# Software-pipelined, hand-ordered issue of the Strassen-style FFN products and the down projection

A Trainium2 kernel in Tile, reviewed for correctness before it was run.

## The reference

~~~python
import jax, jax.numpy as jnp
from jax import lax
import numpy as np
D_MODEL = 1024
BATCH = 1
SEQ = 1024
DEPTH = 1
N_META = 16
HEAD_DIM = 64
MIX_WIDTH = D_MODEL
W_A = MIX_WIDTH // 2
W_B = MIX_WIDTH - W_A
N_HEADS_A = W_A // HEAD_DIM
N_HEADS_B = W_B // HEAD_DIM
CONV_A_WIDTH = 3
CONV_B_WIDTH = 31
IN_PROJ_WIDTH = 3 * W_A + 2 * W_B
D_FF = ((8 * D_MODEL // 3 + 255) // 256) * 256
RMS_EPS = 1e-6
LN_EPS = 1e-5
kernel_name = "hybrid_shortconv_conformer_block"
def rms_norm(x, g):
    xf = x.astype(jnp.float32)
    y = xf * lax.rsqrt(jnp.mean(xf * xf, axis=-1, keepdims=True) + RMS_EPS)
    return (y * g.astype(jnp.float32)).astype(x.dtype)
def layer_norm(x, g, b):
    xf = x.astype(jnp.float32)
    mu = jnp.mean(xf, axis=-1, keepdims=True)
    var = jnp.mean(jnp.square(xf - mu), axis=-1, keepdims=True)
    y = (xf - mu) * lax.rsqrt(var + LN_EPS)
    return (y * g.astype(jnp.float32) + b.astype(jnp.float32)).astype(x.dtype)
def causal_depthwise_conv(u, w):
    k = w.shape[0]
    return lax.conv_general_dilated(
        u, w[:, None, :].astype(u.dtype),
        window_strides=(1,), padding=[(k - 1, 0)],
        dimension_numbers=("NWC", "WIO", "NWC"),
        feature_group_count=u.shape[-1])
def mixer(xn, w_in, conv_a_w, conv_b_w, conv_b_bias, ln_b_gain, ln_b_bias, w_out):
    h = jnp.einsum("btd,de->bte", xn, w_in)
    b_gate, c_gate, h_a, glu_val, glu_gate = jnp.split(
        h, [W_A, 2 * W_A, 3 * W_A, 3 * W_A + W_B], axis=-1)
    y_a = b_gate * causal_depthwise_conv(c_gate * h_a, conv_a_w)
    g = glu_val * jax.nn.sigmoid(glu_gate)
    z = causal_depthwise_conv(g, conv_b_w) + conv_b_bias.astype(g.dtype)
    y_b = jax.nn.silu(layer_norm(z, ln_b_gain, ln_b_bias))
    y = jnp.concatenate([y_a, y_b], axis=-1)
    return jnp.einsum("bte,ed->btd", y, w_out)
def swiglu(xn, w_gate, w_up, w_down):
    a = jnp.einsum("btd,df->btf", xn, w_gate)
    u = jnp.einsum("btd,df->btf", xn, w_up)
    return jnp.einsum("btf,fd->btd", jax.nn.silu(a) * u, w_down)
def setup_inputs(seed: int = 0) -> dict:
    key = jax.random.key(seed)
    ks = jax.random.split(key, 20)
    f32 = jnp.float32
    def nrm(k, shape, scale):
        return jax.random.normal(k, shape, f32) * scale
    def gain(k, n):
        return jnp.ones((DEPTH, n), f32) + 0.05 * jax.random.normal(k, (DEPTH, n), f32)
    return {
        "x": jax.random.normal(ks[0], (BATCH, SEQ, D_MODEL), f32),
        "meta_tokens": nrm(ks[1], (N_META, D_MODEL), 1.0),
        "pre_mix_norm": gain(ks[2], D_MODEL),
        "w_in": nrm(ks[3], (DEPTH, D_MODEL, IN_PROJ_WIDTH), D_MODEL ** -0.5),
        "conv_a_w": nrm(ks[4], (DEPTH, CONV_A_WIDTH, W_A), CONV_A_WIDTH ** -0.5),
        "conv_b_w": nrm(ks[5], (DEPTH, CONV_B_WIDTH, W_B), CONV_B_WIDTH ** -0.5),
        "conv_b_bias": nrm(ks[6], (DEPTH, W_B), 0.02),
        "ln_b_gain": gain(ks[7], W_B),
        "ln_b_bias": nrm(ks[8], (DEPTH, W_B), 0.02),
        "w_out": nrm(ks[9], (DEPTH, MIX_WIDTH, D_MODEL), MIX_WIDTH ** -0.5),
        "post_mix_norm": gain(ks[10], D_MODEL),
        "pre_ffn_norm": gain(ks[11], D_MODEL),
        "w_gate": nrm(ks[12], (DEPTH, D_MODEL, D_FF), D_MODEL ** -0.5),
        "w_up": nrm(ks[13], (DEPTH, D_MODEL, D_FF), D_MODEL ** -0.5),
        "w_down": nrm(ks[14], (DEPTH, D_FF, D_MODEL), D_FF ** -0.5),
        "post_ffn_norm": gain(ks[15], D_MODEL),
    }
def reference(x, meta_tokens, pre_mix_norm, w_in, conv_a_w, conv_b_w, conv_b_bias,
              ln_b_gain, ln_b_bias, w_out, post_mix_norm, pre_ffn_norm,
              w_gate, w_up, w_down, post_ffn_norm):
    b = x.shape[0]
    meta = jnp.broadcast_to(meta_tokens[None].astype(x.dtype), (b, N_META, x.shape[-1]))
    h = jnp.concatenate([meta, x], axis=1)
    for l in range(DEPTH):
        mix = mixer(rms_norm(h, pre_mix_norm[l]), w_in[l], conv_a_w[l], conv_b_w[l],
                    conv_b_bias[l], ln_b_gain[l], ln_b_bias[l], w_out[l])
        h = h + rms_norm(mix, post_mix_norm[l])
        ff = swiglu(rms_norm(h, pre_ffn_norm[l]), w_gate[l], w_up[l], w_down[l])
        h = h + rms_norm(ff, post_ffn_norm[l])
    return h[:, N_META:, :]
_drawn_inputs = setup_inputs
def setup_inputs(seed=0):
    import zlib
    import numpy as np
    out = dict(_drawn_inputs(seed))
    spreads = {}
    factors = {'conv_b_bias': 3.372, 'ln_b_bias': 6.503}
    for name, (base, spread) in spreads.items():
        noise = np.random.default_rng([zlib.crc32(name.encode()), seed]).standard_normal(out[name].shape)
        drawn = base * np.exp(spread * noise) if base else spread * noise
        out[name] = __import__('jax').numpy.asarray(drawn.astype(out[name].dtype))
    for name, factor in factors.items():
        out[name] = (out[name] * factor).astype(out[name].dtype)
    return out
~~~

## The kernel before

This version passed the check below.

~~~python
from contextlib import ExitStack
import concourse.bass as bass
import concourse.tile as tile
from concourse import mybir
from concourse.masks import make_identity
from concourse._compat import with_exitstack
F32 = mybir.dt.float32
F32R = mybir.dt.float32r
I32 = mybir.dt.int32
AF = mybir.ActivationFunctionType
ALU = mybir.AluOpType
PSUM = bass.MemoryType.PSUM
P = 128
D = 1024
SEQ = 1024
META = 16
PAD = 4
TT = PAD + META + SEQ
T3 = TT // 3
CA = 3
CB = 31
TC = SEQ + CA - 1
C3 = TC // 3
G0 = CB - 1 - META - PAD
DFF = 2816
KD = D // P
NF = DFF // P
NP = NF // 2
HALF = SEQ // 2
RMS_EPS = 1e-6
LN_EPS = 1e-5
MAGIC = 1597463007.0
RSCALE = -1.0 / 8192.0
LOW = 2000
HEAD = (1, 6, 7, 7)
O_MIX = 0
O_CA = O_MIX + KD
O_CB = O_CA + 4 * CA
O_CBB = O_CB + 4 * CB
O_LG = O_CBB + 4
O_LB = O_LG + 4
NPAR = O_LB + 4
@with_exitstack
def hybrid_block(ctx: ExitStack, tc: tile.TileContext, xT, x, w_in, w_out, w_gate, w_up, w_down, par, g_post, g_ffn, g_out, out):
    nc = tc.nc
    const = ctx.enter_context(tc.tile_pool(name="const", bufs=1))
    dram = ctx.enter_context(tc.tile_pool(name="dram", bufs=1, space=bass.MemoryType.DRAM))
    wp = ctx.enter_context(tc.tile_pool(name="wp", bufs=3))
    xg = ctx.enter_context(tc.tile_pool(name="xg", bufs=8))
    sm = ctx.enter_context(tc.tile_pool(name="sm", bufs=2))
    tp = ctx.enter_context(tc.tile_pool(name="tp", bufs=5))
    pa = ExitStack()
    aux = pa.enter_context(tc.tile_pool(name="aux", bufs=2, space=PSUM))
    ident = const.tile([P, P], F32, name="ident")
    make_identity(nc, ident)
    pw = aux.tile([P, 512], F32, tag="a", name="warm")
    for i in range(12):
        nc.tensor.matmul(pw[:, :P], ident, ident, start=True, stop=True)
    ones = const.tile([P, P], F32, name="ones")
    nc.vector.memset(ones, 1.0 / 512.0)
    pr = const.tile([P, NPAR], F32, name="pr")
    def big(name, dt=F32R, pool=None):
        return (pool or xg).tile([P, 2 * TT if pool is None else 4 * HALF], dt, tag="x", name=name)
    def blocks(t):
        return t[:, : 4 * HALF].rearrange("p (a b) -> p a b", a=4)
    def load_unit(src, name):
        ws = wp.tile([P, D], F32, tag="ws", name=f"ws_{name}", bufs=3)
        nc.sync.dma_start(ws, src)
        return ws
    def split_unit(ws, name, eng=None):
        wh = wp.tile([P, D], F32R, tag="wh", name=f"wh_{name}")
        wl = wp.tile([P, D], F32R, tag="wl", name=f"wl_{name}")
        nc.scalar.copy(wh, ws)
        (eng or nc.gpsimd).tensor_tensor(wl, ws, wh.bitcast(F32), op=ALU.subtract)
        return wh, wl
    def unit(src, name, eng=None):
        return split_unit(load_unit(src, name), name, eng)
    def mm3(o, lh, ll, rh, rl, start, stop, again=False):
        nc.tensor.matmul(o, lh, rh, start=start, stop=False, skip_group_check=again)
        nc.tensor.matmul(o, lh, rl, start=False, stop=False, skip_group_check=again)
        nc.tensor.matmul(o, ll, rh, start=False, stop=stop, skip_group_check=again)
    def rsqrt_n(ss, inv_n, eps, n, name, more=None):
        v = sm.tile([P, 16], F32, tag="v", name=f"v_{name}")
        b = sm.tile([P, 16], I32, tag="b", name=f"b_{name}")
        s = sm.tile([P, 16], F32, tag="s", name=f"s_{name}")
        t = sm.tile([P, 16], F32, tag="tt", name=f"t_{name}")
        v, b, s, t = v[:, :n], b[:, :n], s[:, :n], t[:, :n]
        nc.vector.tensor_scalar(v, ss, inv_n, eps, op0=ALU.mult, op1=ALU.add)
        if more is not None:
            nc.vector.tensor_scalar(v, more, inv_n, v, op0=ALU.mult, op1=ALU.add)
        nc.vector.tensor_scalar(b, v.bitcast(I32), 1, None, op0=ALU.logical_shift_right)
        nc.vector.tensor_scalar(s.bitcast(I32), b, -1.0, MAGIC, op0=ALU.mult, op1=ALU.add)
        for k in (3.0, 12.0, 768.0):
            if n == 1:
                nc.vector.tensor_scalar(t, s, v, s, op0=ALU.mult, op1=ALU.mult)
            else:
                nc.vector.tensor_tensor(t, s, s, op=ALU.mult)
                nc.vector.tensor_tensor(t, t, v, op=ALU.mult)
            nc.vector.scalar_tensor_tensor(s, t, k, s, op0=ALU.subtract, op1=ALU.mult)
        return s
    p1 = ExitStack()
    ya = ExitStack()
    yap = ya.enter_context(tc.tile_pool(name="yap", bufs=8, side="right"))
    gp = p1.enter_context(tc.tile_pool(name="gp", bufs=4))
    ct = p1.enter_context(tc.tile_pool(name="ct", bufs=2))
    ps1 = p1.enter_context(tc.tile_pool(name="ps1", bufs=2, space=PSUM))
    def units_in(m):
        return w_in[m]
    M_B, M_C, M_H, M_V, M_G = 0, 4, 8, 12, 16
    nc.scalar.dma_start(pr, par)
    xhb = [big(f"xh{j}").rearrange("p (a b) -> p a b", a=2) for j in range(4)]
    xlb = [big(f"xl{j}").rearrange("p (a b) -> p a b", a=2) for j in range(4)]
    for t in xhb + xlb:
        nc.gpsimd.memset(t[:, :, :PAD].bitcast(F32), 0.0)
    xh = [xhb[k // 2][:, k % 2, :] for k in range(KD)]
    xl = [xlb[k // 2][:, k % 2, :] for k in range(KD)]
    def load_x(k):
        t = tp.tile([P, TT], F32, tag="t", name=f"xs{k}")[:, PAD:]
        nc.sync.dma_start(t, xT[k])
        return t
    w0 = {}
    for n in ("g0", "v0"):
        w0[n] = [wp.tile([P, D], dt, tag=tag, name=f"{tag}_in_{n}", bufs=3) for dt, tag in ((F32, "ws"), (F32R, "wh"), (F32R, "wl"))]
    def load_w0(n, m, c):
        nc.sync.dma_start(w0[n][0][:, c], units_in(m)[:, c])
    def split_w0(n, c):
        ws, wh, wl = w0[n]
        nc.scalar.copy(wh[:, c], ws[:, c])
        nc.vector.tensor_tensor(wl[:, c], ws[:, c], wh[:, c].bitcast(F32), op=ALU.subtract)
    sa = [gp.tile([P, G0 + TT], F32, tag="g", name=f"sa{j}")[:, G0 + PAD :] for j in range(2)]
    def split_x(k):
        h, l, t = xh[k][:, PAD:], xl[k][:, PAD:], xs[k]
        g = pr[:, O_MIX + k : O_MIX + k + 1]
        nc.scalar.activation(h, t, AF.Copy, scale=g)
        nc.vector.scalar_tensor_tensor(l, t, g, h.bitcast(F32), op0=ALU.mult, op1=ALU.subtract)
    def square_x(k):
        t = xs[k]
        if k < 2:
            nc.scalar.activation(sa[k], t, AF.Square)
        else:
            nc.scalar.activation(t, t, AF.Square)
            j = int(k in (3, 5))
            (nc.vector, nc.gpsimd)[j].tensor_tensor(sa[j], sa[j], t, op=ALU.add)
    xs = {}
    cut = [slice(0, 2 * P), slice(2 * P, D)]
    for j in range(2):
        load_w0("g0", M_G, cut[j])
        xs[j] = load_x(j)
        load_w0("v0", M_V, cut[j])
    for k in range(2, KD):
        xs[k] = load_x(k)
    for j in range(2):
        split_w0("g0", cut[j])
        split_x(j)
        split_w0("v0", cut[j])
    for k in range(KD):
        if k >= 2:
            split_x(k)
        square_x(k)
    wg0, wv0 = w0["g0"][1:], w0["v0"][1:]
    pg0 = ps1.tile([P, 3, 512], F32, tag="p", name="p_g0")
    pv0 = ps1.tile([P, 3, 512], F32, tag="p", name="p_v0")
    def mm_k(p, w, k, t0, n, parts):
        ks = slice(k * P, (k + 1) * P)
        for j in range(parts):
            ts_ = slice(t0 + j * n, t0 + (j + 1) * n)
            mm3(p[:, j, :n], w[0][:, ks], w[1][:, ks], xh[k][:, ts_], xl[k][:, ts_], k == 0, k == KD - 1)
    for k in range(KD):
        mm_k(pg0, wg0, k, 0, T3, 3)
        mm_k(pv0, wv0, k, 0, T3, 3)
    NT = SEQ // P
    ss = aux.tile([P, 512], F32, tag="a", name="ss_x")
    nc.vector.tensor_tensor(sa[0], sa[0], sa[1], op=ALU.add)
    for i in range(NT + 1):
        c = slice(META + i * P, META + (i + 1) * P) if i < NT else slice(0, META)
        nc.tensor.matmul(ss[: c.stop - c.start, i : i + 1], sa[0][:, c], ones[:, :1], start=True, stop=True)
    sx = sm.tile([P, 16], F32, tag="sx", name="sx")
    nc.gpsimd.memset(sx, 1.0)
    nc.vector.tensor_copy(sx[:, :NT], ss[:, :NT])
    nc.vector.tensor_copy(sx[:META, NT : NT + 1], ss[:META, NT : NT + 1])
    rx = rsqrt_n(sx[:, : NT + 1], 512.0 / D, RMS_EPS, NT + 1, "x")
    rB = gp.tile([P, TT], F32, tag="rB", name="rB", bufs=1)
    nc.gpsimd.memset(rB[:, :PAD], 0.0)
    for i0, i1 in ((NT, NT + 1), (0, 4), (4, 8)):
        pb = aux.tile([P, 512], F32, tag="a", name=f"pb_x{i0}")
        for i in range(i0, i1):
            n = P if i < NT else META
            nc.tensor.transpose(pb[:, (i - i0) * P : (i - i0) * P + n], rx[:n, i : i + 1].broadcast_to([n, P]), ident[:n, :n])
        n = META if i0 == NT else 512
        o = PAD if i0 == NT else PAD + META + i0 * P
        nc.scalar.activation(rB[:, o : o + n], pb[:, :n], AF.Copy, scale=RSCALE)
    r2 = gp.tile([P, TT], F32, tag="r2", name="r2", bufs=1)
    nc.gpsimd.tensor_tensor(r2, rB, rB, op=ALU.mult)
    rB3 = rB.rearrange("p (a b) -> p a b", a=3)
    gpad = []
    def glu(a, pgt, pvt, first):
        sg = tp.tile([P, TT], F32, tag="t", name=f"sg{a}")
        sg3 = sg.rearrange("p (a b) -> p a b", a=3)
        if first:
            nc.scalar.copy(sg3, pgt[:, :, :T3])
            vs = tp.tile([P, TT], F32, tag="t", name=f"vs{a}")
            nc.scalar.copy(vs.rearrange("p (a b) -> p a b", a=3), pvt()[:, :, :T3])
            nc.vector.tensor_tensor(sg, sg, rB, op=ALU.mult)
        else:
            nc.vector.tensor_tensor(sg3, pgt[:, :, :T3], rB3, op=ALU.mult)
        nc.scalar.activation(sg, sg, AF.Sigmoid)
        nc.gpsimd.tensor_tensor(sg, sg, rB, op=ALU.mult)
        gt = gp.tile([P, G0 + TT], F32, tag="g", name=f"g{a}")
        nc.gpsimd.memset(gt[:, :G0], 0.0)
        if first:
            nc.vector.tensor_tensor(gt[:, G0:], vs, sg, op=ALU.mult)
        else:
            nc.vector.tensor_tensor(gt[:, G0:].rearrange("p (a b) -> p a b", a=3), pvt()[:, :, :T3], sg3, op=ALU.mult)
        gpad.append(gt)
    z = [gp.tile([P, SEQ], F32, tag="z", name=f"z{a}") for a in range(4)]
    wb = lambda a, j: pr[:, O_CB + a * CB + j : O_CB + a * CB + j + 1]
    def conv_head(a):
        nc.scalar.activation(z[a], gpad[a][:, 0:SEQ], AF.Identity, scale=wb(a, 0), bias=pr[:, O_CBB + a : O_CBB + a + 1])
        for j in range(1, HEAD[a]):
            t = ct.tile([P, SEQ], F32, tag="ct", name=f"ct{a}{j}")
            nc.scalar.activation(t, gpad[a][:, j : j + SEQ], AF.Copy, scale=wb(a, j))
            nc.gpsimd.tensor_tensor(z[a], z[a], t, op=ALU.add)
    def conv_tail(pieces, psum=True):
        if psum:
            acc = [aux.tile([P, 512], F32, tag="a", name=f"acc{a}{hf}") for a, hf in pieces]
        else:
            acc = [z[a][:, hf * HALF : (hf + 1) * HALF] for a, hf in pieces]
        first = min(HEAD[a] for a, hf in pieces)
        for j in range(first, CB):
            for (a, hf), p in zip(pieces, acc):
                if j < HEAD[a]:
                    continue
                o = z[a][:, hf * HALF : (hf + 1) * HALF]
                s = gpad[a][:, hf * HALF + j : hf * HALF + j + HALF]
                nc.vector.scalar_tensor_tensor(o if j == CB - 1 else p, s, wb(a, j), o if j == HEAD[a] else p, op0=ALU.mult, op1=ALU.add)
    yh, yl = [None] * 8, [None] * 8
    yb = {}
    def chunk_sum(t, src):
        nc.vector.tensor_tensor(t, src(0), src(1), op=ALU.add)
        nc.vector.tensor_tensor(t, t, src(2), op=ALU.add)
        nc.vector.tensor_tensor(t, t, src(3), op=ALU.add)
        return t
    def spread(col, name):
        pb = aux.tile([P, 512], F32, tag="a", name=f"pb_{name}")
        for i in range(4):
            nc.tensor.transpose(pb[:, i * P : (i + 1) * P], col[:, i : i + 1].broadcast_to([P, P]), ident)
        return pb
    def layer_norm(hf):
        hs = slice(hf * HALF, (hf + 1) * HALF)
        zs = chunk_sum(ct.tile([P, SEQ], F32, tag="ct", name=f"zs{hf}")[:, :HALF], lambda a: z[a][:, hs])
        pm = aux.tile([P, 512], F32, tag="a", name=f"pm{hf}")
        nc.tensor.matmul(pm, ones, zs, start=True, stop=True)
        sq = [ct.tile([P, SEQ], F32, tag="ct", name=f"sq{hf}{i}") for i in range(2)]
        for a in range(4):
            nc.vector.tensor_tensor(z[a][:, hs], z[a][:, hs], pm, op=ALU.subtract)
            nc.scalar.activation(sq[a // 2][:, (a % 2) * HALF : (a % 2 + 1) * HALF], z[a][:, hs], AF.Square)
        vs = chunk_sum(sq[0][:, :HALF], lambda a: sq[a // 2][:, (a % 2) * HALF : (a % 2 + 1) * HALF])
        pst = aux.tile([P, 512], F32, tag="a", name=f"pst{hf}")
        for i in range(4):
            nc.tensor.matmul(pst[:, i : i + 1], vs[:, i * P : (i + 1) * P], ones[:, :1], start=True, stop=True)
        var = sm.tile([P, 16], F32, tag="var", name=f"var{hf}")
        nc.vector.tensor_copy(var[:, :4], pst[:, :4])
        r = rsqrt_n(var[:, :4], 1.0, LN_EPS, 4, f"ln{hf}")
        pv = spread(r, f"r{hf}")
        for a in range(4):
            if yh[4 + a] is None:
                if a % 2 == 0:
                    for j in "hl":
                        yb[j] = big(f"yb{j}{a}")[:, : 2 * SEQ].rearrange("p (a b) -> p a b", a=2)
                yh[4 + a] = yb["h"][:, a % 2, :]
                yl[4 + a] = yb["l"][:, a % 2, :]
            zz = z[a][:, hs]
            nc.vector.scalar_tensor_tensor(zz, zz, RSCALE, pv, op0=ALU.mult, op1=ALU.mult)
            nc.scalar.activation(zz, zz, AF.Silu, scale=pr[:, O_LG + a : O_LG + a + 1], bias=pr[:, O_LB + a : O_LB + a + 1])
            nc.scalar.copy(yh[4 + a][:, hs], zz)
            nc.vector.tensor_tensor(yl[4 + a][:, hs], zz, yh[4 + a][:, hs].bitcast(F32), op=ALU.subtract)
    def later():
        return tc.high_priority(offset=-LOW)
    glu(0, pg0, lambda: pv0, True)
    with later():
        conv_head(0)
    def proj(m, name, t0, n, parts):
        w = unit(units_in(m), name)
        p = ps1.tile([P, 3, 512], F32, tag="p", name=f"p_{name}")
        for k in range(KD):
            mm_k(p, w, k, t0, n, parts)
        return p
    def background(a):
        with later():
            conv_head(a)
            if a == 1:
                conv_tail([(0, 0), (0, 1)])
            elif a == 2:
                conv_tail([(1, 0), (2, 0)])
            elif a == 3:
                conv_tail([(3, 0), (1, 1)])
    for a in range(1, 4):
        pgt = proj(M_G + a, f"in_g{a}", 0, T3, 3)
        glu(a, pgt, lambda: proj(M_V + a, f"in_v{a}", 0, T3, 3), False)
        background(a)
    T0 = PAD + META
    rC = r2[:, T0 - CA + 1 :]
    rS = rB[:, T0:]
    for a in range(4):
        pc = proj(M_C + a, f"in_c{a}", T0 - CA + 1, C3, 3)
        cs = tp.tile([P, TT], F32, tag="t", name=f"cs{a}")[:, :TC]
        cs3 = cs.rearrange("p (a b) -> p a b", a=3)
        nc.scalar.copy(cs3, pc[:, :, :C3])
        nc.gpsimd.tensor_tensor(cs, cs, rC, op=ALU.mult)
        ph = proj(M_H + a, f"in_h{a}", T0 - CA + 1, C3, 3)
        nc.vector.tensor_tensor(cs3, ph[:, :, :C3], cs3, op=ALU.mult)
        wa = lambda j: pr[:, O_CA + a * CA + j : O_CA + a * CA + j + 1]
        cv = tp.tile([P, TT], F32, tag="t", name=f"cv{a}")[:, :SEQ]
        nc.scalar.activation(cv, cs[:, 0:SEQ], AF.Copy, scale=wa(0))
        for j in range(1, CA):
            u = tp.tile([P, TT], F32, tag="t", name=f"u{a}{j}")[:, :SEQ]
            nc.scalar.activation(u, cs[:, j : j + SEQ], AF.Copy, scale=wa(j))
            nc.gpsimd.tensor_tensor(cv, cv, u, op=ALU.add)
        nc.gpsimd.tensor_tensor(cv, cv, rS, op=ALU.mult)
        pb = proj(M_B + a, f"in_b{a}", T0, HALF, 2)
        cv2 = cv.rearrange("p (a b) -> p a b", a=2)
        nc.vector.tensor_tensor(cv2, pb[:, 0:2, :], cv2, op=ALU.mult)
        h = yap.tile([P, SEQ], F32R, tag="y", name=f"yh{a}")
        l = yap.tile([P, SEQ], F32R, tag="y", name=f"yl{a}")
        nc.scalar.copy(h, cv)
        nc.vector.tensor_tensor(l, cv, h.bitcast(F32), op=ALU.subtract)
        yh[a], yl[a] = h, l
        if a == 1:
            layer_norm(0)
            with later():
                conv_tail([(2, 1), (3, 1)], psum=False)
    gB = {}
    for name, src in (("post", g_post), ("ffn", g_ffn)):
        t = tp.tile([P, TT], F32, tag="t", name=f"gB_{name}")[:, :D]
        nc.scalar.dma_start(t, src.broadcast_to([P, D]))
        nc.scalar.mul(t, t, RSCALE)
        gB[name] = t
    layer_norm(1)
    p1.close()
    bp = ctx.enter_context(tc.tile_pool(name="bp", bufs=2))
    p2 = ExitStack()
    hp = p2.enter_context(tc.tile_pool(name="hp", bufs=4))
    ps2 = pa.enter_context(tc.tile_pool(name="ps2", bufs=6, space=PSUM))
    jp = ya.enter_context(tc.tile_pool(name="jp", bufs=2))
    hd = [dram.tile([P, D], F32, tag=f"hd{i}", name=f"hd{i}") for i in range(KD)]
    def leave_psum(i, p):
        jk = jp.tile([P, D], F32, tag="jk", name=f"jk{i}")
        s1 = sm.tile([P, 16], F32, tag="s1", name=f"s1_{i}", bufs=3)
        for q in range(2):
            d = slice(q * 512, (q + 1) * 512)
            sq = jp.tile([P, 512], F32, tag="sq", name=f"sq{i}{q}")
            nc.scalar.activation(sq, p[q], AF.Square, accum_out=s1[:, q : q + 1])
            nc.vector.tensor_tensor(jk[:, d], p[q], gB["post"][:, d], op=ALU.mult)
        return jk, s1
    def post_mix(i, jk, s1):
        h = hp.tile([P, D], F32, tag="h", name=f"h{i}")
        nc.sync.dma_start(h, x[i * P : (i + 1) * P, :])
        r1 = rsqrt_n(s1[:, 0:1], 1.0 / D, RMS_EPS, 1, f"pm{i}", s1[:, 1:2])
        nc.vector.scalar_tensor_tensor(h, jk, r1, h, op0=ALU.mult, op1=ALU.add)
        nc.sync.dma_start(hd[i], h)
        return h
    raw = {}
    def ffn_norm(i, h):
        n = tp.tile([P, TT], F32, tag="t", name=f"hn{i}")[:, :D]
        s2 = sm.tile([P, 16], F32, tag="s2", name=f"s2_{i}")
        nc.scalar.activation(n, h, AF.Square, accum_out=s2[:, 0:1])
        r2 = rsqrt_n(s2[:, 0:1], 1.0 / D, RMS_EPS, 1, f"pf{i}")
        nc.vector.scalar_tensor_tensor(n, h, r2, gB["ffn"], op0=ALU.mult, op1=ALU.mult)
        c = slice((i % 4) * P, (i % 4 + 1) * P)
        for q in range(2):
            pt = aux.tile([P, 512], F32, tag="a", name=f"pt{i}_{q}")
            for k in range(4):
                nc.tensor.transpose(pt[:, k * P : (k + 1) * P], n[:, (4 * q + k) * P : (4 * q + k + 1) * P], ident)
            p4 = pt.rearrange("p (a b) -> p a b", a=4)
            nc.scalar.copy(raw[q, i // 4][:, :, c], p4)
            if (q, i // 4) == (0, 0):
                nc.vector.tensor_copy(B11[0][:, :, c], p4)
                nc.vector.tensor_tensor(B11[1][:, :, c], p4, B11[0][:, :, c].bitcast(F32), op=ALU.subtract)
    B11 = [blocks(big(f"B11{j}", pool=bp)) for j in "hl"]
    for q, t in ((0, 0), (1, 1), (0, 1), (1, 0)):
        raw[q, t] = blocks(big(f"raw{q}{t}", F32))
    for grp in ((0, 1, 2), (3, 4, 5), (6, 7)):
        pm = {i: [ps2.tile([P, 512], F32, tag="p", name=f"po{i}{q}") for q in range(2)] for i in grp}
        for k in range(KD):
            w = unit(w_out[k], f"o{grp[0]}_{k}")
            for i in grp:
                c = slice(i * P, (i + 1) * P)
                for q in range(2):
                    d = slice(q * 512, (q + 1) * 512)
                    mm3(pm[i][q], yh[k][:, c], yl[k][:, c], w[0][:, d], w[1][:, d], k == 0, k == KD - 1)
        left = {i: leave_psum(i, pm[i]) for i in grp}
        for i in grp:
            ffn_norm(i, post_mix(i, *left[i]))
    ya.close()
    p2.close()
    pa.close()
    rp = ctx.enter_context(tc.tile_pool(name="rp", bufs=5, side="right", reuse_waits="tile"))
    st = ctx.enter_context(tc.tile_pool(name="st", bufs=13, reuse_waits="tile"))
    psf = ctx.enter_context(tc.tile_pool(name="psf", bufs=8, space=PSUM, reuse_waits="tile"))
    def bank(name):
        return psf.tile([P, 512], F32, tag="p", name=name)
    def piece(name):
        return st.tile([P, 512], F32, tag="s", name=name)
    def add(o, a, b, eng=None):
        (eng or nc.vector).tensor_tensor(o, a, b, op=ALU.add)
    def sub(o, a, b, eng=None):
        (eng or nc.vector).tensor_tensor(o, a, b, op=ALU.subtract)
    def mul(o, a, b, eng=None):
        (eng or nc.vector).tensor_tensor(o, a, b, op=ALU.mult)
    n_ops = [0]
    def operand(src, name):
        t = wp.tile([P, 2, 512], F32R, tag=("wh", "wl")[n_ops[0] % 2], name=f"op_{name}")
        n_ops[0] += 1
        nc.scalar.copy(t[:, 0, :], src)
        sub(t[:, 1, :], src, t[:, 0, :].bitcast(F32))
        return t
    def split_big(src, name, pools):
        o = [blocks(big(f"{name}{j}", pool=p)) for j, p in zip("hl", pools)]
        for h in range(2):
            s = slice(2 * h, 2 * h + 2)
            nc.scalar.copy(o[0][:, s, :], src[:, s, :])
            sub(o[1][:, s, :], src[:, s, :], o[0][:, s, :].bitcast(F32))
        return o
    def halves(f, o, a, b):
        for h in range(2):
            s = slice(2 * h, 2 * h + 2)
            f(o[:, s, :], a[:, s, :], b[:, s, :])
    X = {1: B11}
    r11, r21, r12, r22 = raw[0, 0], raw[1, 0], raw[0, 1], raw[1, 1]
    X[2] = split_big(r21, "B21", (None, None))
    halves(sub, r11, r12, r11)
    X[5] = split_big(r11, "T1", (None, None))
    halves(sub, r11, r22, r11)
    X[6] = split_big(r11, "T2", (rp, rp))
    X[3] = split_big(r22, "B22", (rp, rp))
    halves(sub, r12, r22, r12)
    halves(sub, r21, r21, r11)
    X[7] = split_big(r12, "T3", (None, None))
    X[4] = split_big(r21, "T4", (None, rp))
    names = ("A11", "A12", "A22", "S1", "S2", "S3", "S4")
    gd = {n: [dram.tile([P, 512], F32, tag=f"gd{n}_{j}", name=f"gd{n}_{j}") for j in range(NP)] for n in names}
    class Pair:
        def __init__(self, j):
            self.j, self.w, self.pb, self.v = j, [], {}, {}
            for m, src in enumerate((w_gate, w_up)):
                u = []
                for i in range(2):
                    if (m + i) % 2:
                        t = tp.tile([P, TT], F32, tag="t", name=f"u{j}{m}{i}")[:, :D]
                    else:
                        t = wp.tile([P, D], F32, tag="ws", name=f"u{j}{m}{i}")
                    nc.sync.dma_start(t, src[i * NP + j])
                    u.append(t)
                self.w.append((u[0][:, :512], u[0][:, 512:], u[1][:, :512], u[1][:, 512:]))
        def a_side(self, n, m):
            a11, a12, a21, a22 = self.w[m]
            if n == 1:
                s = a11
            elif n == 6:
                s1 = self.v["S1", m] = piece(f"S1{self.j}{m}")
                add(s1, a21, a22)
                sub(a21, a11, a21)
                sub(a11, s1, a11)
                s = a11
            elif n == 2:
                s = a12
            elif n == 5:
                s = self.v["S1", m]
            elif n == 7:
                s = a21
            elif n == 3:
                sub(a12, a12, a11)
                s = a12
            else:
                s = a22
            return operand(s, f"{n}_{self.j}{m}")
        def product(self, n):
            ops = [self.a_side(n, m) for m in range(2)]
            where = {1: "x1", 2: "x1", 6: "y1", 5: "y2", 7: "x2", 4: "x2", 3: "y3"}[n]
            for m in range(2):
                if n not in (2, 4):
                    self.pb[where, m] = bank(f"{where}{self.j}{m}")
                p = self.pb[where, m]
                for k in range(4):
                    ks = slice(k * P, (k + 1) * P)
                    mm3(p, ops[m][:, 0, ks], ops[m][:, 1, ks], X[n][0][:, k, :], X[n][1][:, k, :], n not in (2, 4) and k == 0, k == 3, n in (2, 4))
            for m in range(2):
                self.leave(n, m, self.pb[where, m])
        def leave(self, n, m, p):
            v, j = self.v, self.j
            if n == 1:
                v["U2", m] = piece(f"U2{j}{m}")
                nc.scalar.copy(v["U2", m], p)
            elif n == 6:
                add(v["U2", m], p, v["U2", m])
            elif n == 2:
                if m == 0:
                    v["G11"] = piece(f"G11{j}")
                    nc.scalar.activation(v["G11"], p, AF.Silu)
                else:
                    mul(v["G11"], p, v["G11"])
                    self.store("A11", v["G11"])
            elif n == 5:
                v["U4", m] = piece(f"U4{j}{m}")
                add(v["U4", m], p, v["U2", m])
            elif n == 7:
                v["C22", m] = piece(f"C22{j}{m}")
                add(v["C22", m], p, v["U4", m])
                self.glu("C22", m)
            elif n == 3:
                add(v["U4", m], p, v["U4", m])
                self.glu("U4", m)
            else:
                add(v["U2", m], p, v["U2", m])
                self.glu("U2", m)
                if m == 1:
                    self.sums()
        def glu(self, c, m):
            v = self.v
            if m == 0:
                nc.scalar.activation(v[c, 0], v[c, 0], AF.Silu)
            else:
                mul(v[c, 0], v[c, 0], v[c, 1], nc.gpsimd)
        def store(self, name, t):
            nc.sync.dma_start(gd[name][self.j], t)
        def sums(self):
            v = self.v
            g11, g12, g21, g22 = v["G11"], v["U2", 0], v["U4", 0], v["C22", 0]
            self.store("A12", g12)
            self.store("A22", g22)
            s1 = piece(f"GS1{self.j}")
            add(s1, g21, g22, nc.gpsimd)
            self.store("S1", s1)
            sub(g21, g11, g21, nc.gpsimd)
            self.store("S3", g21)
            s2 = piece(f"GS2{self.j}")
            sub(s2, s1, g11, nc.gpsimd)
            self.store("S2", s2)
            s4 = piece(f"GS4{self.j}")
            sub(s4, g12, s2, nc.gpsimd)
            self.store("S4", s4)
    first = [Pair(0), Pair(1)]
    for n in (1, 2):
        for q in first:
            q.product(n)
    for q in first:
        for n in (6, 5, 7, 3, 4):
            q.product(n)
    for j in range(2, NP):
        q = Pair(j)
        for n in (1, 6, 2, 5, 7, 3, 4):
            q.product(n)
    gO = tp.tile([P, TT], F32, tag="t", name="gB_out")[:, :D]
    nc.scalar.dma_start(gO, g_out.broadcast_to([P, D]))
    nc.scalar.mul(gO, gO, RSCALE)
    wd = []
    for j in range(NP):
        t = big(f"wd{j}", F32, {0: bp, 1: bp, 2: rp, 3: rp, 10: rp}.get(j))[:, : 2 * D].rearrange("p (a b) -> p a b", a=4)
        nc.sync.dma_start(t, w_down[j].rearrange("p a (b c) -> p (a b) c", b=2))
        wd.append([t[:, i, :] for i in range(4)])
    sp = [[sm.tile([P, 16], F32, tag="sp", name=f"sp{i}", bufs=8)] for i in range(8)]
    hold = {n: blocks(big(n, F32, p)) for n, p in (("E1", rp), ("E5", rp), ("D11", None), ("D22", None))}
    E1, E5, D11, D22 = (hold[n] for n in ("E1", "E5", "D11", "D22"))
    QX = [bank(f"qx{i}") for i in range(4)]
    QY = [bank(f"qy{i}") for i in range(4)]
    def squares(i, dh, src):
        jk = piece(f"jo{i}{dh}")
        nc.scalar.activation(jk, src, AF.Square, accum_out=sp[i][0][:, dh : dh + 1])
    def write(ti, parts):
        s = sp[ti][0]
        h = tp.tile([P, TT], F32, tag="t", name=f"hr{ti}")[:, :D]
        nc.sync.dma_start(h, hd[ti])
        r = rsqrt_n(s[:, 0:1], 1.0 / D, RMS_EPS, 1, f"out{ti}", s[:, 1:2])
        for q, y in enumerate(parts):
            dq = slice(q * 512, (q + 1) * 512)
            if q == 1:
                nc.scalar.activation(y, y, AF.Copy, scale=r)
                add(y, y, h[:, dq], nc.gpsimd)
            else:
                nc.vector.scalar_tensor_tensor(y, y, r, h[:, dq], op0=ALU.mult, op1=ALU.add)
            nc.sync.dma_start(out[ti * P : (ti + 1) * P, dq], y)
    def down(n, an, bside, banks, begin, leave):
        late = []
        for j in range(NP):
            a = piece(f"a{n}_{j}")
            nc.sync.dma_start(a, gd[an][j])
            oa = operand(a, f"da{n}_{j}")
            ob = operand(bside(j), f"db{n}_{j}")
            late.append((j, oa, ob))
            if j >= NP - 2:
                continue
            for i in range(4):
                c = slice(i * P, (i + 1) * P)
                mm3(banks[i], oa[:, 0, c], oa[:, 1, c], ob[:, 0, :], ob[:, 1, :], begin and j == 0, False, not begin)
        for i in range(4):
            c = slice(i * P, (i + 1) * P)
            for j, oa, ob in late[-2:]:
                mm3(banks[i], oa[:, 0, c], oa[:, 1, c], ob[:, 0, :], ob[:, 1, :], False, j == NP - 1, not begin)
            leave(i, banks[i])
    g0, g1 = gO[:, :512], gO[:, 512:]
    def in_place(f, o, a, b):
        def made(j):
            f(wd[j][o], wd[j][a], wd[j][b])
            return wd[j][o]
        return made
    def leave5(i, p):
        nc.scalar.copy(E5[:, i, :], p)
    def leave1(i, p):
        nc.scalar.copy(E1[:, i, :], p)
    def leave2(i, p):
        squares(i, 0, p)
        mul(D11[:, i, :], p, g0)
    def leave6(i, p):
        add(E1[:, i, :], p, E1[:, i, :])
        sub(E5[:, i, :], E1[:, i, :], E5[:, i, :], nc.gpsimd)
    def leave7(i, p):
        t = D22[:, i, :]
        add(t, p, E1[:, i, :])
        squares(4 + i, 1, t)
        mul(t, t, g1, nc.gpsimd)
    def leave3(i, p):
        t = E1[:, i, :]
        add(t, p, t)
        squares(i, 1, t)
        mul(t, t, g1, nc.gpsimd)
        write(i, (D11[:, i, :], t))
    def leave4(i, p):
        t = E5[:, i, :]
        add(t, p, t)
        squares(4 + i, 0, t)
        mul(t, t, g0)
        write(4 + i, (t, D22[:, i, :]))
    down(1, "A11", lambda j: wd[j][0], QX, True, leave1)
    down(5, "S1", in_place(sub, 0, 1, 0), QY, True, leave5)
    down(2, "A12", lambda j: wd[j][2], QX, False, leave2)
    down(6, "S2", in_place(sub, 0, 3, 0), QY, False, leave6)
    down(7, "S3", in_place(sub, 1, 3, 1), QX, True, leave7)
    down(3, "S4", lambda j: wd[j][3], QY, True, leave3)
    down(4, "A22", in_place(sub, 2, 2, 0), QX, False, leave4)
_OUT = (1, SEQ, D)
def kernel(**inputs):
    import numpy as np
    import concourse.bacc as bacc
    from concourse.bass_utils import run_bass_kernel_spmd
    a = {k: np.asarray(v) for k, v in inputs.items()}
    def cols(v, n):
        v = v.reshape(-1, n, P)
        return np.transpose(v, (2, 1, 0)).reshape(P, -1)
    x = a["x"][0]
    tokens = np.concatenate([a["meta_tokens"], x], axis=0)
    par = np.concatenate(
        [
            cols(a["pre_mix_norm"], KD),
            cols(a["conv_a_w"][0], 4),
            cols(a["conv_b_w"][0], 4),
            cols(a["conv_b_bias"], 4),
            cols(a["ln_b_gain"], 4),
            cols(a["ln_b_bias"], 4),
        ],
        axis=1,
    )
    def units(w, n):
        return w.reshape(KD, P, n, P).transpose(2, 1, 0, 3).reshape(n, P, D)
    arrays = {
        "xT": np.ascontiguousarray(tokens.T).reshape(KD, P, META + SEQ),
        "x_tok": x,
        "w_in_u": units(a["w_in"][0], 20),
        "w_out_u": a["w_out"][0].reshape(KD, P, D),
        "w_gate_u": units(a["w_gate"][0], NF),
        "w_up_u": units(a["w_up"][0], NF),
        "w_down_u": a["w_down"][0].reshape(2, NP, P, D).transpose(1, 2, 0, 3),
        "par": par,
        "g_post": a["post_mix_norm"],
        "g_ffn": a["pre_ffn_norm"],
        "g_out": a["post_ffn_norm"],
    }
    arrays = {k: np.ascontiguousarray(v) for k, v in arrays.items()}
    nc = bacc.Bacc("TRN2", target_bir_lowering=False, num_devices=1)
    args = [nc.dram_tensor(k, v.shape, mybir.dt.from_np(v.dtype), kind="ExternalInput").ap() for k, v in arrays.items()]
    args.append(nc.dram_tensor("out", (SEQ, D), F32, kind="ExternalOutput").ap())
    with tile.TileContext(nc, schedule_with_timeline_sim=True) as tc:
        hybrid_block(tc, *args)
    r = run_bass_kernel_spmd(nc, [arrays], core_ids=[0])
    return r.results[0]["out"].reshape(_OUT)
~~~

## The change

The FFN half of the kernel is put under `tc.manual_schedule()` so that its instructions keep the written order. Operand splits are issued two products ahead of their matmuls, and each PSUM evacuation is issued one product behind. The next weight pair is requested about one pair early. The down projection becomes a flat `work` list with loads six steps ahead and operand splits two steps ahead, so that the TensorEngine always has prepared work.

~~~diff
--- before.py
+++ after.py
@@ -473,20 +473,18 @@
                 s = a12
             else:
                 s = a22
             return operand(s, f"{n}_{self.j}{m}")
-        def product(self, n):
-            ops = [self.a_side(n, m) for m in range(2)]
+        def product(self, n, ops):
             where = {1: "x1", 2: "x1", 6: "y1", 5: "y2", 7: "x2", 4: "x2", 3: "y3"}[n]
             for m in range(2):
                 if n not in (2, 4):
                     self.pb[where, m] = bank(f"{where}{self.j}{m}")
                 p = self.pb[where, m]
                 for k in range(4):
                     ks = slice(k * P, (k + 1) * P)
                     mm3(p, ops[m][:, 0, ks], ops[m][:, 1, ks], X[n][0][:, k, :], X[n][1][:, k, :], n not in (2, 4) and k == 0, k == 3, n in (2, 4))
-            for m in range(2):
-                self.leave(n, m, self.pb[where, m])
+            return lambda: [self.leave(n, m, self.pb[where, m]) for m in range(2)]
         def leave(self, n, m, p):
             v, j = self.v, self.j
             if n == 1:
                 v["U2", m] = piece(f"U2{j}{m}")
@@ -538,19 +536,31 @@
             self.store("S2", s2)
             s4 = piece(f"GS4{self.j}")
             sub(s4, g12, s2, nc.gpsimd)
             self.store("S4", s4)
-    first = [Pair(0), Pair(1)]
-    for n in (1, 2):
-        for q in first:
-            q.product(n)
-    for q in first:
-        for n in (6, 5, 7, 3, 4):
-            q.product(n)
-    for j in range(2, NP):
-        q = Pair(j)
-        for n in (1, 6, 2, 5, 7, 3, 4):
-            q.product(n)
+    order_ = ExitStack()
+    order_.enter_context(tc.manual_schedule())
+    pairs = {0: Pair(0), 1: Pair(1)}
+    order = [(j, n) for n in (1, 2) for j in range(2)] + [(j, n) for j in range(2) for n in (6, 5, 7, 3, 4)]
+    order += [(j, n) for j in range(2, NP) for n in (1, 6, 2, 5, 7, 3, 4)]
+    def a_side(s):
+        if s >= len(order):
+            return
+        j, n = order[s]
+        if n == 1 and 2 <= j + 1 < NP and j:
+            pairs[j + 1] = Pair(j + 1)
+        made[s] = [pairs[j].a_side(n, m) for m in range(2)]
+    made = {}
+    LEAD = 2
+    last = None
+    for s in range(LEAD):
+        a_side(s)
+    for s, (j, n) in enumerate(order):
+        done = pairs[j].product(n, made.pop(s))
+        if last:
+            last()
+        a_side(s + LEAD)
+        last = done
     gO = tp.tile([P, TT], F32, tag="t", name="gB_out")[:, :D]
     nc.scalar.dma_start(gO, g_out.broadcast_to([P, D]))
     nc.scalar.mul(gO, gO, RSCALE)
     wd = []
@@ -578,26 +588,47 @@
                 add(y, y, h[:, dq], nc.gpsimd)
             else:
                 nc.vector.scalar_tensor_tensor(y, y, r, h[:, dq], op0=ALU.mult, op1=ALU.add)
             nc.sync.dma_start(out[ti * P : (ti + 1) * P, dq], y)
+    work, made, loads = [], {}, {}
     def down(n, an, bside, banks, begin, leave):
-        late = []
-        for j in range(NP):
-            a = piece(f"a{n}_{j}")
-            nc.sync.dma_start(a, gd[an][j])
-            oa = operand(a, f"da{n}_{j}")
-            ob = operand(bside(j), f"db{n}_{j}")
-            late.append((j, oa, ob))
-            if j >= NP - 2:
-                continue
-            for i in range(4):
+        for j in range(NP - 2):
+            work.append([n, j, an, bside, [(banks[i], i, j, begin and j == 0, False, not begin, None) for i in range(4)]])
+        work.append([n, NP - 2, an, bside, []])
+        work.append([n, NP - 1, an, bside, [(banks[i], i, j, False, j == NP - 1, not begin, leave) for i in range(4) for j in (NP - 2, NP - 1)]])
+    def load(s):
+        if s < len(work):
+            n, j, an = work[s][:3]
+            loads[s] = piece(f"a{n}_{j}")
+            nc.sync.dma_start(loads[s], gd[an][j])
+    def sides(s):
+        if s < len(work):
+            n, j, an, bside, _ = work[s]
+            made[n, j] = operand(loads.pop(s), f"da{n}_{j}"), operand(bside(j), f"db{n}_{j}")
+    def run():
+        AHEAD = 6
+        for s in range(AHEAD):
+            load(s)
+        for s in range(LEAD):
+            sides(s)
+        last()
+        left = []
+        for s, (n, _, _, _, mms) in enumerate(work):
+            for bank_, i, j, b, e, again, leave in mms:
                 c = slice(i * P, (i + 1) * P)
-                mm3(banks[i], oa[:, 0, c], oa[:, 1, c], ob[:, 0, :], ob[:, 1, :], begin and j == 0, False, not begin)
-        for i in range(4):
-            c = slice(i * P, (i + 1) * P)
-            for j, oa, ob in late[-2:]:
-                mm3(banks[i], oa[:, 0, c], oa[:, 1, c], ob[:, 0, :], ob[:, 1, :], False, j == NP - 1, not begin)
-            leave(i, banks[i])
+                oa, ob = made[n, j]
+                mm3(bank_, oa[:, 0, c], oa[:, 1, c], ob[:, 0, :], ob[:, 1, :], b, e, again)
+                if e:
+                    left.append((leave, i, bank_))
+            load(s + AHEAD)
+            if s + LEAD < len(work):
+                sides(s + LEAD)
+            if mms and not mms[-1][4]:
+                for f, i, bank_ in left:
+                    f(i, bank_)
+                left = []
+        for f, i, bank_ in left:
+            f(i, bank_)
     g0, g1 = gO[:, :512], gO[:, 512:]
     def in_place(f, o, a, b):
         def made(j):
             f(wd[j][o], wd[j][a], wd[j][b])
@@ -636,8 +667,10 @@
     down(6, "S2", in_place(sub, 0, 3, 0), QY, False, leave6)
     down(7, "S3", in_place(sub, 1, 3, 1), QX, True, leave7)
     down(3, "S4", lambda j: wd[j][3], QY, True, leave3)
     down(4, "A22", in_place(sub, 2, 2, 0), QX, False, leave4)
+    run()
+    order_.close()
 _OUT = (1, SEQ, D)
 def kernel(**inputs):
     import numpy as np
     import concourse.bacc as bacc
~~~

## The check

The check is the build for the chip, then a run in the instruction-level simulator with its race detector on. The run must end, and the outputs must be finite and agree with the reference within bounds. The ways it can end:

A. it passes
B. a data race: two accesses to the same memory (SBUF, PSUM or DRAM) that nothing orders, a PSUM bank conflict among them
C. a semaphore race: a wait that different increments can meet, or an increment or clear that is not ordered with a wait and can change what the wait sees
D. deadlock or hang: instructions wait on each other for ever, whether the build finds the cycle, the simulator stops, or the run times out
E. NaN or inf turns up in an output or on the way
F. wrong values: finite, but they differ from the reference by more than the check allows
G. a read of memory that was never written or still holds another tile's data, or an access out of bounds
H. the build refuses the kernel: no space, an operand or instruction that the hardware rules do not allow, or a check of the builder such as low-precision accumulation
I. the chip stops the program with an error

## The review, before the run

**PSUM accumulators read late.** Products 2 and 4 add into the banks of 1 and 7, so `leave(1)` and `leave(7)` must be issued before that.
- For pairs 2 to 10 the order is 1, 6, 2, 5, 7, 3, 4. `last()` issues `leave(1)` after product 6 and `leave(7)` after product 3, both in time.
- For pairs 0 and 1 the order (0,1), (1,1), (0,2), (1,2) puts `leave(0,1)` before product (0,2) and `leave(1,1)` before (1,2).
- The returned lambda looks up `self.pb[where, m]` late, but `where` is local and the entry does not change within a pair.
- At most three two-bank groups are live, for example x1, y1, y2. That is 6 of 8 banks.

**Down projection banks.** The sequence 1, 5, 2, 6, 7, 3, 4 alternates QX and QY. `left` is flushed after the first matmuls of the next entry, which use the other four banks. `leave2` therefore precedes the `begin` of 7 on QX, and `leave6` precedes that of 3 on QY. Start, stop and `again` flags match the old code.

**Operand slots.** `wh` and `wl` have three slots each, and a product or step takes one of each.
- After `product(s)`, `a_side(s + LEAD)` reuses the slots of s-1, whose matmuls are already issued.
- The empty step NP-2 holds NP-2, NP-1 and the next entry's 0, exactly three. Step NP-1 reads both of its operands before `sides` wants another.

**Weight slots, the doubtful place.** A pair takes two `ws` (three slots) and two `t` (five slots).
- `Pair(0)` and `Pair(1)` want four `ws` at once, and `Pair(2)` is requested inside `a_side(1)`.
- Pair 1's last load waits for `a_side(0,3)`, index 7. It is first needed by `a_side(1,6)`, index 9.
- Pair 2's last load waits for `a_side(1,3)`, index 12. It is needed from index 14 on.
- In steady state Pair j+1's last load waits for `a_side(j,3)`, which is before any use of that pair.
- This is acyclic if order is kept per engine. If the manual order were one global list with slots taken along it, the fourth `ws` could never be placed and the build would report deadlock.

**Stores behind a blocked load.** `store` shares the sync queue with the Pair loads, so stores wait behind the blocked load.
- In the first window pair 0 ends with G11, U2, U4, C22, GS1, GS2, GS4 and pair 1 holds U2 twice and G11, 10 pieces. The transient peak is about 12 of 13.
- `leave(1,7)` would want a fourteenth, but by then `a_side(12)` has been issued and pair 0's stores are ahead of Pair 3's loads.
- Later windows peak near 10. No operand needed to unblock the load depends on a delayed store.

**Transition.** `run()` loads six pieces while pair 10 holds five, 11 in all. `sides(0)` and `sides(1)` free two before `last()` adds GS1, GS2, GS4. The early loads read only A11 for j = 0 to 5, stored long before. S1 and later names are loaded after `last()`. The `wd` loads wait only on issued products. `rp` holds wd2, wd3, wd10, E1, E5 (five), and `xg` holds wd4 to wd9, D11, D22 (eight).

**Values.** The in-place chains (`sub(a11, s1, a11)`, `sub(a12, a12, a11)`, `in_place`) run in the old order, since `a_side` and `sides` follow `order` and `work`. `made` is rebound only after the first loop drains, and the inner `made` in `in_place` is local. `run` reads the final `last`. The sums of squares for `write` are complete: columns from leave2 and leave3, then leave7 and leave4. The split arithmetic is untouched.

**Races.** The Trainium skill's page "PSUM — Partial Sum Buffer" says same-bank, same-quadrant access by two engines is a hardware error. The delayed evacuations remain tracked tile accesses, so generated waits still order them. The DRAM tiles `gd` and `hd` are tracked the same way.

**Least trust:** the early `Pair(j + 1)` against three `ws` slots, under the unseen semantics of `manual_schedule`.

A 0.63, B 0.02, C 0.01, D 0.25, E 0.01, F 0.02, G 0.02, H 0.03, I 0.01

Forecast: A

## The result

The version passed the check. It also gave the right result on a Trainium2 chip.

## An earlier try

An earlier version of this change produced NaN or inf:

~~~text
NonfiniteError: gdS1_10_3345 has 65536 nan elements, 100%
~~~

From that version to this one:

~~~diff
--- before.py
+++ after.py
@@ -610,6 +610,7 @@
             load(s)
         for s in range(LEAD):
             sides(s)
+        last()
         left = []
         for s, (n, _, _, _, mms) in enumerate(work):
             for bank_, i, j, b, e, again, leave in mms:
~~~

## Why

The riskiest place is the last evacuation, and the earlier try decides it. The FFN loop runs `done = pairs[j].product(n, made.pop(s))`, then `last()`, then `last = done`. Each trip after the first therefore evacuates the product before it, and the loop ends with one lambda uncalled.

`order` ends with (10, 4), so that lambda is `leave(4, m)` for pair 10. For m == 1 it calls `self.sums()`, the only place that stores A12, A22 and S1 to S4.

Without `last()` in `run()`, those six DRAM tiles of pair 10 are never written. A11 of pair 10 is stored by `leave(2)`, issued after product (10, 5). The first `down` call reads A11 and the second reads S1, so S1 of pair 10 is the first unwritten tile reached.

The error fits: `gdS1_10_3345 has 65536 nan elements, 100%`. The name carries j = 10, and 65536 is 128 × 512, a whole tile. The one added line cures it.

The line also stands early enough. S1 for j = 10 is `work` entry 21, and `load(s + AHEAD)` with `AHEAD = 6` issues it at s = 15. `last()` runs before that loop starts, so the store precedes the load in code and tile tracking orders the two.

**PSUM reuse in the FFN.** Products 2 and 4 add onto the banks of 1 and 7.
- In the steady order 1, 6, 2, 5, 7, 3, 4, `leave(1)` is issued after product 6 and `leave(7)` after product 3, each before the accumulating product.
- Had 2 followed 1 directly within one pair, the U2 copy would be issued after product 2 and would hold the sum of both products (not run).
- For pairs 0 and 1 the interleave (0,1), (1,1), (0,2), (1,2) puts one product between.

**PSUM reuse in the down projection.** `left` is flushed after the first matmuls of the next group, by `if mms and not mms[-1][4]`. Groups 1, 5, 2, 6, 7, 3, 4 alternate QX and QY, so those matmuls touch the other four banks. `leave1` still runs before group 2 adds to QX.

**Operand slots.** Each step takes one `wh` and one `wl` of three. The empty entry for j = 9 lets entries 9, 10 and the next group's first be live together, which is exactly three. Entry 10 issues both of their matmul sets before `sides` asks for another. A `LEAD` of 3 would ask for a fourth while three were unread (not run).

**Weight slots.** `Pair(0)` and `Pair(1)` ask for four `ws` tiles of three.
- In code order the waiter, Pair 1's last load, comes first. The holder is Pair 0's first `ws` tile, whose final reads are in `a_side` for (0, 3), index 7.
- The waiting load fills a21 and a22 of `w_up`, first read by `a_side` for (1, 6), index 9.
- The load blocks the sync queue while scalar and vector go on to index 7, so there is no cycle.
- Stores queue behind the waiting Pair loads. The 13 `piece` slots cover this until `a_side` index 12 has been issued, which frees Pair 2's last load. Pair 3's loads are written later still.

The pass shows that `manual_schedule` does not require the fourth `ws` slot before later code of other engines. The evidence does not show how the scheduler assigns slots, how much margin the 13 pieces leave, or how much time the change saves.

## On a chip

The simulator pass left open the real timing of TensorE writes against ScalarE and VectorE reads of a PSUM bank, and the accumulate bits that an earlier kernel leaves behind; both rest on the skill page "PSUM — Partial Sum Buffer". In the code, each accumulation group opens with its start flag set, or deliberately continues a bank already opened. The chip gave the right result, though nothing shown says how many runs that covers.

## The review in hindsight

The forecast was right. The step that decided it was following the delayed evacuation to its end: "S1 and later names are loaded after `last()`", together with "`run` reads the final `last`". The earlier try shows that this hand-over is where the change really broke, yet the review gave it a few clauses and did not say what its absence would do.

The review named the `ws` slots as least trusted and put 0.25 on a deadlock. Its own counts closed the per-engine case: the last load waits for index 7 and is needed at index 9. What stayed open was whether slots are taken along one global order, which the kernel text alone could not settle; the pass did.

One figure is loose. Pair 2's last load is said to be needed "from index 14 on", but that tile holds a21 and a22 of `w_up`, first read at (2, 6), index 15. The slip is on the safe side.

## What to carry to other kernels

When work is delayed by one trip, count the calls: a loop that runs the previous trip's closure leaves one uncalled, and a drain must stand before the first reader of what it stores. Check which outputs hang only on that final closure; here one missing call left six whole DRAM tiles of pair 10 unwritten. When evacuation is delayed, list for each bank the next matmul that adds to it or restarts it, and see that the read is issued first. When loads are hoisted past their slot count, place the waiting load and the release in code order, and check that nothing before the release needs that load or a store queued behind it.
